# A change to a kernel

A Trainium2 kernel in raw Bass. Each change is traced through the code before it is run; then its result is given, and at the end why.

## The inputs

From the reference program:

~~~python
D_MODEL = 2048
BATCH = 1
SEQ = 256
DEPTH = 1
GLA_HEADS = 4
GLA_DK = 256
GLA_DV = 512
GLA_GATE_RANK = 16
GLA_GATE_TEMP = 16.0
GLA_CHUNK = 64
DSA_HEADS = 16
DSA_HEAD_DIM = 128
IDX_HEADS = 16
IDX_DIM = 64
DSA_TOPK = 256
DSA_QBLOCK = 128
MEM_LEN = 256
XATTN_HEADS = 4
XATTN_HEAD_DIM = D_MODEL // XATTN_HEADS
PEER_HEADS = 8
PEER_NKEYS = 128
PEER_NEXPERTS = PEER_NKEYS * PEER_NKEYS
PEER_KEY_DIM = 256
PEER_HALF = PEER_KEY_DIM // 2
PEER_TOPK = 16
PEER_BLOCK = 64
ROPE_THETA = 10000.0
RMS_EPS = 1e-6
IN_WIDTHS = (
    GLA_HEADS * GLA_DK,
    GLA_HEADS * GLA_DK,
    GLA_HEADS * GLA_DV,
    GLA_HEADS * GLA_DV,
    GLA_GATE_RANK,
    DSA_HEADS * DSA_HEAD_DIM,
    DSA_HEAD_DIM,
    DSA_HEAD_DIM,
    IDX_HEADS * IDX_DIM,
    IDX_DIM,
    IDX_HEADS,
    D_MODEL,
    D_MODEL,
)
IN_DIM = sum(IN_WIDTHS)
kernel_name = "hybrid_gla_dsa_peer_block"
_drawn_inputs = setup_inputs
def setup_inputs(seed: int = 0) -> dict:
    key = jax.random.key(seed)
    ks = jax.random.split(key, 24)
    f32 = jnp.float32
    D = D_MODEL
    L = DEPTH
    def nrm(k, shape, scale):
        return jax.random.normal(k, shape, f32) * scale
    def gain(k, shape):
        return 1.0 + 0.02 * jax.random.normal(k, shape, f32)
    return {
        "x": nrm(ks[0], (BATCH, SEQ, D), 1.0),
        "mem": nrm(ks[1], (BATCH, MEM_LEN, D), 1.0),
        "positions": jnp.broadcast_to(jnp.arange(SEQ, dtype=jnp.int32), (BATCH, SEQ)),
        "norm_mix_g": gain(ks[2], (L, D)),
        "w_in": nrm(ks[3], (L, D, IN_DIM), D ** -0.5),
        "gla_gate_w2": nrm(ks[4], (L, GLA_GATE_RANK, GLA_HEADS * GLA_DK), GLA_GATE_RANK ** -0.5),
        "gla_gate_b": nrm(ks[5], (L, GLA_HEADS * GLA_DK), 0.1),
        "gla_head_norm_g": gain(ks[6], (L, GLA_HEADS, GLA_DV)),
        "w_proj_gla": nrm(ks[7], (L, GLA_HEADS * GLA_DV, D), (GLA_HEADS * GLA_DV) ** -0.5),
        "w_proj_dsa": nrm(ks[8], (L, DSA_HEADS * DSA_HEAD_DIM, D), (DSA_HEADS * DSA_HEAD_DIM) ** -0.5),
        "w_out": nrm(ks[9], (L, D, D), D ** -0.5),
        "norm_x_g": gain(ks[10], (L, D)),
        "norm_mem_g": gain(ks[11], (L, D)),
        "w_xq": nrm(ks[12], (L, D, XATTN_HEADS * XATTN_HEAD_DIM), D ** -0.5),
        "w_xk": nrm(ks[13], (L, D, XATTN_HEADS * XATTN_HEAD_DIM), D ** -0.5),
        "w_xv": nrm(ks[14], (L, D, XATTN_HEADS * XATTN_HEAD_DIM), D ** -0.5),
        "w_xo": nrm(ks[15], (L, XATTN_HEADS * XATTN_HEAD_DIM, D), (XATTN_HEADS * XATTN_HEAD_DIM) ** -0.5),
        "norm_ffn_g": gain(ks[16], (L, D)),
        "peer_wq": nrm(ks[17], (L, D, PEER_HEADS * PEER_KEY_DIM), D ** -0.5),
        "peer_sub_keys": nrm(ks[18], (L, PEER_HEADS, 2, PEER_NKEYS, PEER_HALF), PEER_HALF ** -0.5),
        "peer_u": nrm(ks[19], (L, PEER_NEXPERTS, D), D ** -0.5),
        "peer_v": nrm(ks[20], (L, PEER_NEXPERTS, D), 0.5),
        "norm_final_g": gain(ks[21], (D,)),
    }
def setup_inputs(seed=0):
    import zlib
    import numpy as np
    out = dict(_drawn_inputs(seed))
    spreads = {}
    factors = {'gla_head_norm_g': 2.787,
     'norm_x_g': 4.819,
     'norm_mem_g': 3.886,
     'norm_final_g': 7.622,
     'norm_ffn_g': 5.867}
    for name, (base, spread) in spreads.items():
        noise = np.random.default_rng([zlib.crc32(name.encode()), seed]).standard_normal(out[name].shape)
        drawn = base * np.exp(spread * noise) if base else spread * noise
        out[name] = jnp.asarray(drawn.astype(out[name].dtype))
    for name, factor in factors.items():
        out[name] = (out[name] * factor).astype(out[name].dtype)
    return out
~~~

## The kernel

This version passes the check below. Parts that the changes do not touch are left out, as marked.

~~~python
from contextlib import ExitStack, contextmanager
import numpy as np
import concourse.bass as bass
from concourse import mybir
F32 = mybir.dt.float32
F32R = mybir.dt.float32r
I32 = mybir.dt.int32
U32 = mybir.dt.uint32
ALU = mybir.AluOpType
ACT = mybir.ActivationFunctionType
AX = mybir.AxisListType
P = 128
T = 256
TT = T // P
D = 2048
KT = D // P
# ... lines 17 to 20 left out
GLA_H, DK, DV, RANK = 4, 256, 512, 16
# ... lines 22 to 24 left out
XH, XD = 4, D // 4
PEER_H, NKEYS, PTOP = 8, 128, 16
GROUPS = TT * PEER_H
RING = 8
BATCH = 4
VCOLS = D // 2
# ... lines 31 to 39 stand in the diff
                  ("d_q", DSA_H * DH), ("d_k", DH), ("d_v", DH), ("i_q", IDX_H * IDX_D), ("i_k", IDX_D), ("i_w", IDX_H),
                  ("gate_a", D), ("gate_b", D)):
    COL[_name] = _at
    _at += _w
IN_DIM = _at
# ... lines 45 to 57 left out
C_IDENT = 0
C_MASK = P
C_COLS = C_MASK + P * len(LEVELS)
C_IOTA = C_COLS + 8
C_END = C_IOTA + NKEYS
# ... lines 63 to 86 left out
class Chain:
    def __init__(self, eng, sem, apart):
        self.eng, self.sem, self.apart, self.base, self.n = eng, sem, apart, 0, 0
    def __call__(self, *steps):
        for ins in steps:
            ins.then_inc(self.sem, 1)
            self.n += 1
        self.apart(self.sem, self.base + self.n)
    @contextmanager
    def loop(self, lo, hi, per):
        start = self.base + self.n
        with self.eng.Fori(lo, hi) as i:
            self.base, self.n = i * per + (start - lo * per), 0
            yield i
            assert self.n == per, f"the body has {self.n} chained steps, not {per}"
        self.base, self.n = start + (hi - lo) * per, 0
class Apart:
    def __init__(self, eng, met):
        self.eng, self.met, self.value = eng, met, eng.alloc_register("wait_value")
    def __call__(self, sem, value):
        if isinstance(value, int):
            wait(self.eng, sem, value)
        else:
            self.eng.reg_mov(self.value, value)
            self.eng.wait_ge(self.met, 1)
            self.eng.wait_ge(sem, self.value)
def wait(eng, sem, value):
    if not isinstance(value, int) or value > 0:
        eng.wait_ge(sem, value)
def hybrid_block(nc, a):
    ctx = ExitStack()
    sems = {}
    def sem(name):
        if name not in sems:
            sems[name] = ctx.enter_context(nc.semaphore(name))
        return sems[name]
    base = (nc.sbuf_base + 63) // 64 * 64
    K = 1024
    def sb(name, shape, at, dt=F32):
        return nc.alloc_sbuf_tensor_at("b_" + name, [P] + list(shape), dt, offset=base + int(at))[:]
    RAW, HI, LO, ACTV, ATTN, HT, SCR, MRG, WRK, SML = (0, 32 * K, 48 * K, 64 * K, 96 * K, 128 * K, 144 * K, 160 * K,
# ... lines 128 to 144 left out
    ROWS = DH + IDX_H + RANK
# ... lines 146 to 181 left out
    skN = sb("skN", [2 * PEER_H, P], MRG)
    skT = sb("skT", [2 * PEER_H, P], MRG + 8 * K)
    qp = sb("qp", [2, 2, T], MRG)
    sims = sb("sims", [GROUPS, 2, NKEYS], SCR)
    R = MRG + 4 * K
    sc = sb("sc", [2, NKEYS], R)
    sc2 = sb("sc2", [2, NKEYS], R + K)
    cand = sb("cand", [PTOP, PTOP], R + 2 * K)
    cand2 = sb("cand2", [PTOP, PTOP], R + 3 * K)
    u_ring = sb("u_ring", [RING, D], ACTV)
    u_first = sb("u_first", [RING // 2, D], RAW)
# ... lines 193 to 200 stand in the diff
    v_hi = sb("v_hi", [2, VCOLS], SCR, F32R)
    v_lo = sb("v_lo", [2, VCOLS], SCR + 8 * K, F32R)
    gfin = sb("gfin", [D], HT)
    consts = sb("consts", [C_END], SML)
    s1 = SML + 4 * ((C_END + 7) // 8 * 8)
# ... lines 206 to 214 left out
    isel_all = sb("isel_all", [2, GROUPS * PTOP], s1 + 4 * K + 384)
    w_all = sb("w_all", [GROUPS * PTOP], s1 + 6 * K + 384)
    turned = sb("turned", [3, T], SML + 4 * C_MASK)
# ... lines 218 to 223 left out
    tif = sb("tif", [2, PTOP], s0 + 256)
    cv = sb("cv", [PTOP], s0 + 384)
    ci = sb("ci", [PTOP], s0 + 448, U32)
    cpart = sb("cpart", [2, PTOP], s0 + 512, U32)
    cpartf = sb("cpartf", [2, PTOP], s0 + 640)
    s2 = s1 + 8 * K + 384
    negmax = sb("negmax", [8], s2)
    psums = sb("psums", [8], s2 + 32)
    prec = sb("prec", [8], s2 + 64)
    gsum = sb("gsum", [8], s2 + 96)
    stat = sb("stat", [8], s2 + 128)
# ... lines 235 to 241 stand in the diff
    ident = consts[:, C_IDENT:C_IDENT + P]
    def const(n):
        return consts[:, n:n + 1]
    def mask(n):
        return consts[:, C_MASK + n * P:C_MASK + (n + 1) * P]
    bank = [nc.alloc_psum_tensor(f"bank{n}", [P, 512], F32)[:] for n in range(8)]
# ... lines 248 to 257 left out
    def load_pair(sp, apart, p, sources):
        for c, (w, col) in enumerate(sources):
            rows = w.rearrange("(q k p) n -> q p k n", q=UQ, p=P)
            for q in range(UQ):
                apart(w_split, unit(p, c, q) - 2 * UQ + 1)
                sp.dma_start(raw[:, UQ * c + q], rows[q][:, :, bass.ds(col, CH)]).then_inc(w_landed[UQ * c + q], 16)
    def split_high(act, p, c):
        for q in range(UQ):
            act.wait_ge(w_landed[UQ * c + q], p * 16 + 16)
            wait(act, units_used, unit(p, c, q) - UQ + 1)
            act.activation(w_hi[:, q], raw[:, UQ * c + q], ACT.Copy).then_inc(w_high, 1)
# ... lines 269 to 272 left out
    def multiply(pe, p, c, hi, lo, tokens_out=False, operand=None):
        wait(pe, bank_free[c], p)
        for q in range(UQ):
# ... lines 276 to 278 left out
            for n in range(2):
                for k in range(UK):
                    kt = UK * q + k
                    for t, (x, w) in enumerate(((hi, w_hi), (lo, w_hi), (hi, w_lo))):
# ... lines 283 to 286 left out
                        mm = pe.matmul(proj[c][:, n], lhs, rhs, start=(q == 0 and n == 0 and k == 0 and t == 0),
# ... lines 288 to 305 left out
    def squares(eng, tag, src, quarters, on_activation=True):
# ... lines 307 to 321 left out
    def norm_root(act, tag):
        act.wait_ge(sem("norm_sums"), nth(NORMS, tag) + 1)
        act.activation(rstd, bank[6][:, 0:T], ACT.Sqrt, scale=1.0 / D, bias=const(EPSC)).then_inc(sem("norm_root"), 1)
    def norm_scale(dve, link, tag, src, row, quarters=range(4)):
        for q in quarters:
# ... lines 327 to 329 left out
            for k in range(4 * q, 4 * q + 4):
                ins = dve.scalar_tensor_tensor(out=scr[:, k], in0=src[:, k], scalar=gains[:, row + k:row + k + 1], in1=rstd,
                                               op0=ALU.mult, op1=ALU.mult)
            ins.then_inc(sem("normed"), 1)
    def normed(eng, tag, quarters=4):
        eng.wait_ge(sem("normed"), nth(NORMS, tag, 4) + quarters)
    def operand_high(act, tag, src, hi):
        for q in range(4):
            if tag in NORMS:
                normed(act, tag, q + 1)
            act.activation(hi[:, 4 * q:4 * q + 4], src[:, 4 * q:4 * q + 4], ACT.Copy).then_inc(sem("operand_high"), 1)
# ... lines 341 to 343 left out
    def operand_low(eng, tag, src, hi, lo, pool=False, quarters=range(4)):
# ... lines 345 to 355 left out
    TURNED = ("x", "mem")
    def turn_in(pe, tag, src, steps=range(8)):
        before = nth(TURNED, tag, 8)
        for j in steps:
            wait(pe, sem("copied_in"), before + j - 3 if j > 3 else 0)
            for k in range(2):
                for t in range(TT):
                    mm = pe.transpose(bank[2 + j % 4][:, k * T + t * P:k * T + (t + 1) * P],
                                      src[:, t, (2 * j + k) * P:(2 * j + k + 1) * P], ident)
            mm.then_inc(sem("turned_in"), 1)
    def copy_in(act, tag, dst, steps=range(8)):
        before = nth(TURNED, tag, 8)
        for j in steps:
            act.wait_ge(sem("turned_in"), before + j + 1)
            act.activation(dst[:, 2 * j:2 * j + 2], bank[2 + j % 4].rearrange("p (k t) -> p k t", k=2),
# ... lines 371 to 376 stand in the diff
        else:
            with eng.Fori(lo, hi) as i:
                body(i)
    FIRST_DQ, LAST_DQ = 2 * DQ, 2 * GB - 1
    def chunk_in(s, lo, hi):
        return not isinstance(s, int) or lo <= s <= hi
    u_landed = [sem(f"u_landed{s}") for s in range(RING)]
# ... lines 384 to 389 left out
    def _(sp):
        apart = Apart(sp, w_split)
# ... lines 392 to 401 left out
        def stream(first, lo, hi, w, col=0):
# ... lines 403 to 415 left out
        for first, name in ((XK, "w_xk"), (WO, "w_out"), (XV, "w_xv"), (XQ, "w_xq"), (XO, "w_xo"), (PQ, "peer_wq")):
            stream(first, 0, 4, square(name))
        sp.wait_ge(sem("dotted"), PEER_H * PTOP)
        sp.wait_ge(sem("seeded"), 1)
        v_rows = a["peer_v"][0]
        def load_values(b, first=False):
            for n in range(4 * BATCH):
                if not (first and n < 4):
                    apart(sem("v_split"), b * 4 * BATCH + (n - 3))
                rows = v_rows[bass.ds(b * 2 * BATCH * P + n // 2 * P, P)]
                sp.dma_start(v_raw[n % 4], rows[:, n % 2 * VCOLS:(n % 2 + 1) * VCOLS]).then_inc(v_landed[n % 4], 16)
        load_values(0, first=True)
        with sp.Fori(1, NKEYS // (2 * BATCH)) as b:
            load_values(b)
        sp.wait_ge(sem("v_split"), 2 * NKEYS - 2)
# ... lines 431 to 438 left out
    def _(pool):
        apart = Apart(pool, sem("keep_ready"))
# ... lines 441 to 455 left out
        pool.wait_ge(sem("cross_scored"), XH)
        pool.dma_start(skN, a["peer_sub_keys"][0].rearrange("h s n d -> n (h s) d")).then_inc(sem("keys_landed"), 16)
        operand_low(pool, "h3", scr, att_hi, att_lo, pool=True)
        normed(pool, "h3")
        pool.wait_ge(sem("h_rows"), 8)
# ... lines 461 to 467 stand in the diff
            pool.tensor_copy(stage_idx[:, slot], idx_all[:, bass.ds(g * PTOP, PTOP)]).then_inc(sem("idx_staged"), 1)
            apart(sem("idx_staged"), g + 1)
            for k in range(PTOP):
                if early and k == 0:
                    pool.wait_ge(units_used, unit(PQ, 0))
                if early and k == RING // 2:
                    pool.wait_ge(w_split, unit(END, 0))
                if early and k == RING + RING // 2:
                    pool.wait_ge(units_used, unit(END, 0))
                if not early or k >= RING:
                    apart(sem("dotted"), g * PTOP + (k - RING + 1))
# ... lines 479 to 529 stand in the diff
            w = spread[:, :, b * BATCH:(b + 1) * BATCH].rearrange("p a i t -> p i a t")
            hi, lo = (x[:, slot].rearrange("p i (a t) -> p i a t", a=TT) for x in (e_hi, e_lo))
# ... lines 532 to 538 stand in the diff
        pool.wait_ge(sem("first_split"), 1)
        pool.wait_ge(sem("e_split"), first - 1)
        pool.wait_ge(sem("idx_staged"), GROUPS)
        for phase in range(4):
            steps = sorted([(8 * j, "batch", first + 6 * phase + j + 1) for j in range(6)] +
                           [(3 * k - 5, "row", k) for k in range(PTOP)])
            for _, what, k in steps:
                if what == "batch":
                    split_weights(k, k % 2)
                else:
                    n = phase * PTOP + k
                    wait(pool, sem("late_used"), n - 1)
# ... lines 551 to 556 left out
    def _(act):
        act.dma_start(consts, a["consts"]).then_inc(sem("consts_landed"), 16)
        for dst, src in ((gain_rows[G_MIX:G_X], a["norm_mix_g"][0].rearrange("(k p) -> k p", p=P)),
# ... lines 560 to 565 left out
            act.dma_start(dst, src).then_inc(sem("gains_landed"), 16)
# ... lines 567 to 570 left out
        act.activation(gains, bank[7][:, 0:G_ROWS], ACT.Copy).then_inc(sem("gains_ready"), 1)
# ... lines 572 to 574 left out
        for n, tab in enumerate((sin_d, cos_d, sin_i, cos_i)):
            act.wait_ge(sem("angles"), n + 1)
            act.activation(tab, tab, ACT.Sin).then_inc(sem("tables"), 1)
        def swap_halves(src, w, done):
            for s in range(0, P, w):
                o = s ^ w
                ins = act.activation(swap[s:s + w, 0:src.shape[1]], src[o:o + w], ACT.Copy)
            ins.then_inc(done, 1)
        act.wait_ge(sem("small_done"), 3)
        operand_ready(act, "x")
        swap_halves(bank[2][:, 0:T].unsqueeze(1), IDX_D // 2, sem("small_swapped"))
# ... lines 586 to 597 left out
        def dsa_exp(j, par):
            for hh in range(2):
                n = 2 * par + hh
                act.wait_ge(sem("dsa_max"), j * 2 + hh + 1)
                for t, (lo, hi) in enumerate(((0, 1), (1, 3))):
                    ins = act.activation(probs[:, n, lo:hi], probs[:, n, lo:hi], ACT.Exp,
                                         bias=negmax[:, 2 * n + t:2 * n + t + 1], accum_out=psums[:, 2 * n + t:2 * n + t + 1])
# ... lines 605 to 644 left out
        def gate_step(first, gate_evac=sigmoid_gate):
# ... lines 646 to 656 left out
        act.activation(ge, ge, ACT.Exp, scale=-1.0).then_inc(sem("gate_exp"), 1)
        act.wait_ge(sem("gate_exp"), 1)
        act.activation(ge, ge, ACT.Ln, bias=1.0).then_inc(sem("gate_ln"), 1)
# ... lines 660 to 756 left out
        def cross_high(h):
            act.wait_ge(sem("cross_out"), h + 1)
            for n in range(2):
                ins = act.activation(act_hi[:, 4 * h + 2 * n:4 * h + 2 * n + 2], bank[6 + n].rearrange("p (e t) -> p e t", e=2),
# ... lines 761 to 782 left out
        for j in range(8):
            act.wait_ge(sem("rows_turned"), j + 1)
            act.activation(hN[:, j // 4, (j % 4) * 512:(j % 4 + 1) * 512], bank[2 + j % 4], ACT.Copy).then_inc(sem("h_rows"), 1)
# ... lines 786 to 798 left out
        act.activation(stat[:, 0:2], gsum[:, 0:2], ACT.Sqrt, scale=1.0 / D, bias=const(EPSC)).then_inc(sem("row_root"), 1)
        def peer_pair(p, i, last=False):
            def evac(p, c):
                multiplied(act, p, c)
                wait(act, sem("peer_scored"), i * 2 - 2 + c + 1)
                act.activation(qp[:, c], proj[c], ACT.Copy).then_inc(bank_free[c], 1)
# ... lines 805 to 810 left out
            for c in range(2):
                act.wait_ge(sem("peer_scored"), i * 2 + c + 1)
                view = bank[2 + c].rearrange("p (s t n) -> p s t n", s=2, t=TT)
                for t in range(TT):
                    dst = sims[:, bass.ds(i * 2 + (t * PEER_H + c), 1)].rearrange("p g s n -> p (g s) n")
                    ins = act.activation(dst, view[:, :, t], ACT.Copy)
                ins.then_inc(sem("sims_ready"), 1)
        act.wait_ge(sem("keys_ready"), 4)
# ... lines 819 to 834 stand in the diff
            act.activation(gelu, dots, ACT.Gelu_apprx_tanh).then_inc(sem("gelu_ready"), 1)
        def values_high(at, steps, first=False):
            for n in steps:
                act.wait_ge(v_landed[n % 4], at * 16 + (n // 4 + 1) * 16)
                if not (first and n < 2):
                    act.wait_ge(sem("v_high_used"), at * 4 + (n - 1))
                act.activation(v_hi[:, n % 2], v_raw[n % 4], ACT.Copy).then_inc(sem("v_high"), 1)
        peer_pair(PQ, 0)
        peer_pair(PQ + 1, 1)
        gate_exp(0)
        peer_pair(PQ + 2, 2)
        gate_exp(1)
        peer_pair(PQ + 3, 3, last=True)
        expert_gelu(0)
        gate_exp(2)
        gate_exp(3)
# ... lines 851 to 871 stand in the diff
        values_high(4, range(16))
        for phase in range(4):
            with act.Fori(0, 4) as i:
                values_high(i * 3 + (LATE_UNIT // 4 + 12 * phase), range(12))
            if phase % 2 == 0:
                act.wait_ge(sem("late_dots"), 2 * phase + 4)
                act.activation(gelu, dots, ACT.Gelu_apprx_tanh).then_inc(sem("gelu_ready"), 1)
        with act.Fori(14, 16) as b:
            values_high(b * 4, range(16))
        for n in (0, 1, 4, 5, 2, 3, 6):
            act.wait_ge(sem("v_used"), 2 * NKEYS - 1 + n % 4 // 2)
            ins = act.activation(hN[:, n // 4, n % 4 * 512:(n % 4 + 1) * 512], bank[n], ACT.Square, accum_out=gsum[:, n:n + 1])
        ins.then_inc(sem("out_squares"), 1)
        act.wait_ge(sem("out_summed"), 1)
        act.activation(stat[:, 6:8], stat[:, 6:8], ACT.Sqrt, scale=1.0 / D, bias=const(EPSC)).then_inc(sem("out_root"), 1)
    @block.tensor
    def _(pe):
        pe.wait_ge(sem("consts_landed"), 16)
# ... lines 890 to 893 left out
        pe.transpose(bank[7][:, 0:G_ROWS], gain_rows[0:G_ROWS], ident[0:G_ROWS, 0:G_ROWS]).then_inc(sem("gains_turned"), 1)
# ... lines 895 to 899 left out
        def small(out, lhs, rhs):
            for k in range(KT):
                normed(pe, "x", k // 4 + 1)
                mm = pe.matmul(out, lhs(k), rhs(k), start=(k == 0), stop=(k == KT - 1))
# ... lines 904 to 906 left out
        for t in range(TT):
            mm = small(bank[4][:, t * ROWS:(t + 1) * ROWS], lambda k: scr[:, k, t * P:(t + 1) * P],
                       lambda k: small_w[:, k, 2 * P:])
        mm.then_inc(sem("small_done"), 1)
        operand_ready(pe, "x")
        def index_scores(s):
            if s == 0:
                pe.wait_ge(sem("small_roped"), 2)
                pe.wait_ge(sem("small_copied"), 1)
                for t in range(TT):
                    mm = pe.transpose(bank[7][0:RANK, t * P:(t + 1) * P], low_rows[:, t], ident)
# ... lines 918 to 1044 left out
        def run(first, lo, hi, hi_op, lo_op, tokens_out=False):
# ... lines 1046 to 1058 left out
        def cross_logits(h):
            pe.wait_ge(bank_free[1], XQ + h + 1)
            for t in range(TT):
                for k in range(4):
                    mm = pe.matmul(bank[2 + h % 2][:, t * T:(t + 1) * T], qx[:, h % 2, k, t * P:(t + 1) * P], kcT[:, 4 * h + k],
                                   start=(k == 0), stop=(k == 3))
            mm.then_inc(sem("cross_scored"), 1)
        def cross_turn(h):
            pe.wait_ge(sem("cross_probs"), h + 1)
            for m in range(2):
                for t in range(TT):
                    mm = pe.transpose(bank[4 + h % 2][:, m * T + t * P:m * T + (t + 1) * P], px[:, h % 2, t, m * P:(m + 1) * P],
                                      ident)
            mm.then_inc(sem("cross_turned"), 1)
        def cross_values(h):
            pe.wait_ge(sem("cross_probsT"), h + 1)
            wait(pe, sem("cross_operand"), h)
            for e in range(4):
                for m in range(2):
                    o = h * XD + e * P
                    mm = pe.matmul(bank[6 + e // 2][:, (e % 2) * T:(e % 2 + 1) * T], vcN[:, m, o:o + P], pxT[:, h % 2, m],
# ... lines 1080 to 1099 left out
        def turn_rows(steps):
            for j in steps:
# ... lines 1102 to 1104 left out
                for k in range(4):
                    mm = pe.transpose(bank[2 + j % 4][:, k * P:(k + 1) * P], hT[:, (j % 4) * 4 + k, t * P:(t + 1) * P], ident)
                mm.then_inc(sem("rows_turned"), 1)
        turn_rows(range(8))
        norm_sum(pe, "h3")
        for g in range(2 * PEER_H):
            if g % 4 == 0:
                pe.wait_ge(sem("h_rows"), 5 + g // 4)
            mm = pe.transpose(bank[2 + g // 4][:, (g % 4) * P:(g % 4 + 1) * P], skN[:, g], ident)
            if g % 4 == 3:
                mm.then_inc(sem("keys_turned"), 1)
        def peer_pair(i):
# ... lines 1117 to 1120 left out
            for c in range(2):
                pe.wait_ge(bank_free[c], i + PQ + 1)
                wait(pe, sem("sims_ready"), i * 2 + c - 1)
                for s in range(2):
                    for t in range(TT):
                        o = (s * TT + t) * NKEYS
                        mm = pe.matmul(bank[2 + c][:, o:o + NKEYS], qp[:, c, s, t * P:(t + 1) * P],
                                       skT[:, bass.ds(i * 4 + 2 * c + s, 1)].rearrange("p g n -> p (g n)"), start=True, stop=True)
                mm.then_inc(sem("peer_scored"), 1)
# ... lines 1130 to 1158 stand in the diff
                               skip_group_check=True)
            return mm
        def values(b, first=False, last=False):
            for n in range(4 * BATCH):
                if first and n == 0:
                    pe.wait_ge(sem("first_split"), 1)
                elif n % (2 * BATCH) == 0:
                    pe.wait_ge(sem("e_split"), b * 2 + n // (2 * BATCH))
                pe.wait_ge(sem("v_split"), b * 4 * BATCH + n + 1)
                slot, i, v = n // (2 * BATCH), n // 2 % BATCH, n % 2
                for parts, x, done in (((e_hi, e_lo), v_hi, "v_high_used"), ((e_hi,), v_lo, "v_used")):
                    for t in range(TT):
                        for e in parts:
                            for m in range(2):
                                mm = pe.matmul(bank[4 * t + 2 * v + m], e[:, slot, i, t * P:(t + 1) * P],
                                               x[:, v, m * 512:(m + 1) * 512], start=False,
                                               stop=(last and n >= 4 * BATCH - 2 and x is v_lo), skip_group_check=True)
# ... lines 1176 to 1191 stand in the diff
            values(b)
        pe.wait_ge(sem("late_used"), 4 * PTOP)
        for n in range(4):
            pe.matmul(bank[4 + n], ident, late_sum[:, n * 512:(n + 1) * 512], start=False, stop=False, skip_group_check=True)
        values(NKEYS // (2 * BATCH) - 1, last=True)
    @block.vector
    def _(dve):
        link = Chain(dve, sem("vector_step"), Apart(dve, sem("ones_ready")))
# ... lines 1200 to 1220 left out
        dve.wait_ge(sem("tables"), 4)
        for tab, sgn in ((sin_d, SGN_D), (sin_i, SGN_I)):
            link(dve.tensor_scalar(tab, tab, const(sgn), None, ALU.mult))
        def rope(src, n, cos_t, sin_t, out, done, bank_done=None):
            wide = [P, n, T]
            ins = dve.tensor_tensor(rot[:, 0:n], src, cos_t.unsqueeze(1).broadcast_to(wide), ALU.mult)
            if bank_done is not None:
                ins.then_inc(bank_done, 1)
# ... lines 1229 to 1231 left out
        rope(bank[2][:, 0:T].unsqueeze(1), 1, cos_i, sin_i, kiT.unsqueeze(1), sem("small_roped"))
        dve.wait_ge(sem("small_swapped"), 2)
        rope(bank[3][:, 0:T].unsqueeze(1), 1, cos_d, sin_d, kdT.unsqueeze(1), sem("small_roped"))
        def index_add(s):
            if s == 0:
                dve.wait_ge(sem("small_copied"), 1)
            for h in range(4 * s, 4 * s + 4):
                dve.wait_ge(sem("idx_relued"), h + 1)
                wait(dve, sem("idx_added"), h)
                for t, (lo, hi) in enumerate(((0, P), (P, 3 * P))):
                    w = idx_w[:, t, h:h + 1]
                    if h == 0:
                        ins = dve.tensor_scalar(score[:, lo:hi], relu[:, 0, lo:hi], w, None, ALU.mult)
                    else:
                        ins = dve.scalar_tensor_tensor(out=score[:, lo:hi], in0=relu[:, h % 2, lo:hi], scalar=w,
# ... lines 1247 to 1431 left out
        def run(first, lo, hi, evac=None):
# ... lines 1433 to 1504 left out
        def route(g):
            at = bass.ds(g * PTOP, PTOP)
            link(dve.tensor_copy(sc, sims[:, bass.ds(g, 1)].rearrange("p g s n -> p (g s) n")))
            top16(*[(tv[:, s], ti[:, s], sc[:, s], sc2[:, s]) for s in range(2)])
            wait(dve, sem("gate_exped"), g)
# ... lines 1510 to 1522 left out
            dve.scalar_tensor_tensor(out=idx_all[:, at], in0=isel_all[:, 0, at], scalar=float(NKEYS), in1=isel_all[:, 1, at],
                                     op0=ALU.mult, op1=ALU.add).then_inc(sem("routed"), 1)
            dve.wait_ge(sem("gate_exped"), g + 1)
            link(dve.reciprocal(stat[:, 5:6], stat[:, 5:6]))
            link(dve.tensor_scalar(gates_all[:, at], egate, stat[:, 5:6], None, ALU.mult))
        def dot_rows(g, t):
            for k in range(PTOP):
                dve.wait_ge(u_landed[k % RING], g * 32 + (k // RING + 1) * 16)
                u = row_tile(k, first=isinstance(g, int) and g == 0)
                dve.tensor_tensor_reduce(u, u, xnN[:, t], 1.0, 0.0, ALU.mult, ALU.add, dots[:, k:k + 1]
                                         ).then_inc(sem("dotted"), 1)
        def weigh(g):
# ... lines 1535 to 1554 stand in the diff
                if not (first and n < 2):
                    dve.wait_ge(sem("v_used"), at * 4 + (n - 1))
                dve.tensor_tensor(v_lo[:, n % 2], v_raw[n % 4], v_hi[:, n % 2].bitcast(F32), ALU.subtract
                                  ).then_inc(sem("v_split"), 1)
        def late_rows(g, phase):
            with dve.Fori(0, 4) as i:
                for k in range(4):
                    at = i * 3 + (LATE_UNIT // 4 + 12 * phase)
                    values_low(at, (3 * k,))
                    dve.wait_ge(sem(f"late_landed{k % 2}"), i * 32 + (phase * 128 + k // 2 * 16 + 16))
                    row = late_row[k % 2]
# ... lines 1566 to 1568 left out
                    else:
                        dve.wait_ge(sem("late_used"), i * 4 + (phase * PTOP + k))
# ... lines 1571 to 1573 left out
                    if phase % 2 == 0 and k == 3:
                        dve.wait_ge(sem("late_used"), i * 4 + (phase * PTOP + 4))
                        dve.tensor_copy(dots[:, bass.ds(i * 4, 4)], late_dots).then_inc(sem("late_dots"), 1)
# ... lines 1577 to 1590 left out
        dve.wait_ge(sem("sims_ready"), PEER_H)
# ... lines 1592 to 1596 left out
            route(g + 3)
            weigh(g)
        with link.loop(8, EARLY - 1, ROUTE_PER) as g:
            dot_rows(g, 1)
            route(g + 3)
# ... lines 1602 to 1611 stand in the diff
        dve.tensor_tensor(lo, spread[:, :, 0:BATCH].rearrange("p a i t -> p i a t"), hi.bitcast(F32), ALU.subtract
                          ).then_inc(sem("first_split"), 1)
        values_low(0, range(2, 16), first=True)
        values_low(4, range(16))
        for n, g in enumerate(LATE):
# ... lines 1617 to 1621 left out
            dve.wait_ge(sem("weights_ready"), g + 1)
# ... lines 1623 to 1625 left out
        dve.wait_ge(sem("v_used"), 2 * NKEYS)
# ... lines 1627 to 1657 left out
~~~

## The check

Each version is built for the chip and then run in the instruction-level simulator with its race detector on. The run must end, and the outputs must be finite and agree with the reference within bounds. A version can fail by a data race, a semaphore race, a deadlock, NaN or inf, wrong values, a read of memory that it has not written, or a refusal by the build. The simulator fills memory that was never written with NaN and refuses most reads of bytes that still belong to an earlier tile. The race detector takes semaphore waits and drains, with what follows from them, as order. Queue order serves between TensorE's matmuls and transposes, except in the row-tile case below; on another engine it does not order a compute instruction's write after an earlier compute instruction's read, whatever the distance. It also counts as data races, when nothing orders them, two engines on one PSUM bank and 32-partition quadrant, reads included; two matmuls from different row tiles of one tiling mode into one bank and quadrant; and two Pool instructions in which different Q7 cores both read or both write the same 16 partitions, the cores being counted from each operand's start partition. A wait on an engine's compute instruction covers its earlier compute instructions. Most reads of SBUF or PSUM bytes last written under another tensor's name are refused, padding included.

## Change 1, to the kernel above

~~~diff
--- before.py
+++ after.py
@@ -31,9 +31,11 @@
 LATE = (GROUPS - 2, GROUPS - 1)
 EARLY = LATE[0]
 LATE_UNIT = 32
-ALONE = 6
-PLACES = 8
-SPREAD = 16
+UNIT = 4
+UNITS = T // UNIT
+KEPT = 8
+COLS = 6
+ROWS_HELD = 2
 COL = {}
 _at = 0
 for _name, _w in (("g_q", GLA_H * DK), ("g_k", GLA_H * DK), ("g_v", GLA_H * DV), ("g_r", GLA_H * DV), ("g_low", RANK),
@@ -193,8 +195,9 @@
     spread = sb("spread", [TT, NKEYS, P], RAW)
     late_row = [sb(f"late_row{n}", [D], RAW + n * 64 * K) for n in range(2)]
     late_sum = sb("late_sum", [D], RAW + 8 * K)
-    row_hot = sb("row_hot", [RING, NKEYS], MRG)
-    col_hot = sb("col_hot", [SPREAD, NKEYS], MRG + 8 * K)
+    row_hot = sb("row_hot", [ROWS_HELD, UNIT, NKEYS], MRG)
+    col_ring = sb("col_ring", [COLS, UNIT, NKEYS], MRG + 4 * K)
+    col_kept = sb("col_kept", [KEPT, UNIT, NKEYS], SCR)
     e_hi = sb("e_hi", [2, BATCH, T], MRG, F32R)
     e_lo = sb("e_lo", [2, BATCH, T], MRG + 8 * K, F32R)
     v_raw = [sb(f"v_raw{n}", [VCOLS], (HT if n < 2 else WRK + 4 * K) + n % 2 * 4 * K + n // 2 * 4 * K) for n in range(4)]
@@ -235,7 +238,6 @@
     egate = sb("egate", [PTOP], s2 + 160)
     dots = sb("dots", [PTOP], s2 + 224)
     gelu = sb("gelu", [PTOP], s2 + 288)
-    stage_place = sb("stage_place", [3, SPREAD], s2 + 672)
     late_dots = sb("late_dots", [4], s2 + 864)
     stage_idx = sb("stage_idx", [4, PTOP], s2 + 416, U32)
     assert base + s2 + 880 <= nc.sbuf_usable_end
@@ -371,6 +373,17 @@
                            ACT.Copy).then_inc(sem("copied_in"), 1)
     def row_tile(k, first=False):
         return u_first[:, k - RING // 2] if first and RING // 2 <= k < RING else u_ring[:, k % RING]
+    def col_at(u):
+        first = UNITS // 2
+        if u < first:
+            return col_ring[:, 2 + u % (COLS - 2)]
+        return col_kept[:, u - first] if u < first + KEPT else col_ring[:, (u - first - KEPT) % COLS]
+    def cols_of(maker):
+        rest = range(UNITS // 2 + KEPT, UNITS)
+        pool = [u for u in rest if (u - UNITS // 2) % 4 != 3]
+        if maker == "pool":
+            return pool
+        return [u for u in range(UNITS) if u not in pool]
     def over(eng, lo, hi, body):
         if hi - lo == 1:
             body(lo)
@@ -461,7 +474,7 @@
         for t in range(TT):
             pool.dma_start(xnN[:, t], a["norm_ffn_g"][0].partition_broadcast(P)).then_inc(sem("ffn_gain_landed"), 16)
         u_rows = a["peer_u"][0]
-        def gather_rows(g, slot, early=False, chunk=None):
+        def gather_rows(g, slot, early=False):
             pool.wait_ge(sem("routed"), g + 1)
             if not early:
                 apart(sem("dotted"), g * PTOP + (1 - RING))
@@ -479,51 +492,27 @@
                 pool.indirect_dma_start(row_tile(k, early), None, u_rows,
                                         bass.IndirectOffsetOnAxis(ap=stage_idx[:, slot, k:k + 1], axis=0)
                                         ).then_inc(u_landed[k % RING], 16)
-                if chunk is not None and k % 4 == 3:
-                    if k > PTOP // 2:
-                        mark_places(chunk + 1, (chunk + 1) * SPREAD, part=k // 4 - 2)
-                    elif not isinstance(g, int) or g > PEER_H:
-                        mark_places(chunk, chunk * SPREAD, part=k // 4 + 2)
-        def mark_places(c, before, count=SPREAD, part=None):
-            if not part:
-                if isinstance(c, int) and c % PEER_H == 0:
-                    pool.wait_ge(sem("tables_turned"), c // PEER_H + 1)
-                apart(sem("places_marked"), before)
-                apart(sem("rows_marked"), before if count == SPREAD else ALONE * SPREAD)
-                pool.tensor_copy(stage_place, turned[:, :, bass.ds(c * SPREAD, SPREAD)]).then_inc(sem("place_staged"), 1)
-                apart(sem("place_staged"), c + 1)
-            for k in range(count) if part is None else range(4 * part, 4 * part + 4):
-                if not isinstance(c, int) or c > 0:
-                    apart(sem("token_spread"), c * SPREAD + (k + 1 - SPREAD))
-                pool.tensor_scalar(col_hot[:, k], consts[:, C_IOTA:], stage_place[:, 1, k:k + 1], None, ALU.is_equal
-                                   ).then_inc(sem("places_marked"), 1)
-                if count == SPREAD:
-                    if not isinstance(c, int) or c > 0 or k >= RING:
-                        apart(sem("token_spread"), c * SPREAD + (k + 1 - RING))
-                    pool.tensor_scalar(row_hot[:, k % RING], consts[:, C_IOTA:], stage_place[:, 0, k:k + 1],
-                                       stage_place[:, 2, k:k + 1], ALU.is_equal, ALU.mult).then_inc(sem("rows_marked"), 1)
+        def pool_cols():
+            pool.wait_ge(sem("tables_turned"), 2)
+            for u in cols_of("pool"):
+                pool.wait_ge(sem("unit_spread"), max(UNITS // 2, u - COLS + 1))
+                for k in range(UNIT):
+                    at = UNIT * u + k
+                    ins = pool.tensor_scalar(col_at(u)[:, k], consts[:, C_IOTA:], turned[:, 1, at:at + 1], None, ALU.is_equal)
+                ins.then_inc(sem("cols_by_pool"), 1)
         gather_rows(0, 0, early=True)
         pool.wait_ge(sem("sims_ready"), PEER_H)
         gather_rows(1, 1)
         with pool.Fori(1, 4) as i:
             for s in range(2):
                 gather_rows(i * 2 + s, s)
-        gather_rows(8, 0, chunk=-1)
-        gather_rows(9, 1, chunk=0)
-        with pool.Fori(0, 2) as i:
-            for n in range(2):
-                gather_rows(i * 2 + (10 + n), n, chunk=i * 2 + (1 + n))
-        for part in (2, 3):
-            mark_places(ALONE - 1, (ALONE - 1) * SPREAD, part=part)
-        def marked(c):
-            return c * PLACES + ALONE * (SPREAD - PLACES)
+        with pool.Fori(4, EARLY // 2) as i:
+            for s in range(2):
+                gather_rows(i * 2 + s, s)
         pool.wait_ge(sem("routed"), GROUPS)
         for n, g in enumerate(LATE):
             pool.tensor_copy(stage_idx[:, 2 + n], idx_all[:, g * PTOP:(g + 1) * PTOP]).then_inc(sem("idx_staged"), 1)
-        for c in range(ALONE, PEER_H + 1):
-            mark_places(c, marked(c), PLACES)
-        with pool.Fori(PEER_H + 1, GROUPS) as c:
-            mark_places(c, marked(c), PLACES)
+        pool_cols()
         def split_weights(b, slot):
             if b > 1:
                 apart(sem("v_used"), (b - 1) * 2 * BATCH)
@@ -532,7 +521,7 @@
             pool.tensor_copy(hi, w).then_inc(sem("e_high"), 1)
             apart(sem("e_high"), b)
             pool.tensor_tensor(lo, w, hi.bitcast(F32), ALU.subtract).then_inc(sem("e_split"), 1)
-        pool.wait_ge(sem("spread_copied"), T // 4)
+        pool.wait_ge(sem("spread_copied"), UNITS)
         first = LATE_UNIT // (2 * BATCH)
         for b in range(1, first + 1):
             split_weights(b, b % 2)
@@ -819,16 +808,39 @@
         def gate_exp(g):
             act.wait_ge(sem("cands_ready"), g + 1)
             act.activation(egate, cv, ACT.Exp, bias=stat[:, 4:5], accum_out=stat[:, 5:6]).then_inc(sem("gate_exped"), 1)
-        def spread_out(c, t):
-            for m in range(SPREAD // 4):
-                act.wait_ge(sem("token_spread"), c * SPREAD + 4 * m + 4)
-                act.activation(spread[:, t, :, bass.ds(c * SPREAD + (4 * m - t * P), 4)].rearrange("p i t -> p t i"),
-                               bank[m % 2].rearrange("p (t i) -> p t i", t=4),
-                               ACT.Copy).then_inc(sem("spread_copied"), 1)
-        def turned_tables(t):
-            act.wait_ge(sem("tables_in_bank"), t + 1)
-            act.activation(turned[:, :, t * P:(t + 1) * P], bank[0][:, 0:3 * P].rearrange("p (n t) -> p n t", n=3), ACT.Copy
+        def copy_unit(u):
+            act.wait_ge(sem("unit_spread"), u + 1)
+            t, at = divmod(UNIT * u, P)
+            act.activation(spread[:, t, :, at:at + UNIT].rearrange("p i t -> p t i"),
+                           bank[u % 2].rearrange("p (t i) -> p t i", t=UNIT), ACT.Copy).then_inc(sem("spread_copied"), 1)
+        apart_hot = Chain(act, sem("hot_step"), Apart(act, sem("consts_landed")))
+        def distance(out, table, u):
+            for k in range(UNIT):
+                at = UNIT * u + k
+                ins = act.activation(out[:, k], consts[:, C_IOTA:], ACT.Abs, scale=-1.0, bias=turned[:, table, at:at + 1])
+            return ins
+        def make_cols(u):
+            apart_hot(distance(col_at(u), 1, u))
+            act.activation(col_at(u), col_at(u), ACT.Relu, scale=-1.0, bias=1.0).then_inc(sem("cols_by_act"), 1)
+        def make_unit(u):
+            row = row_hot[:, u % ROWS_HELD]
+            wait(act, sem("unit_spread"), u - ROWS_HELD + 1)
+            apart_hot(distance(row, 0, u), distance(col_at(u), 1, u))
+            act.activation(col_at(u), col_at(u), ACT.Relu, scale=-1.0, bias=1.0).then_inc(sem("cols_by_act"), 1)
+            apart_hot(act.activation(row, row, ACT.Relu, scale=-1.0, bias=1.0))
+            for k in range(UNIT):
+                at = UNIT * u + k
+                ins = act.activation(row[:, k], row[:, k], ACT.Copy, scale=turned[:, 2, at:at + 1])
+            ins.then_inc(sem("rows_by_act"), 1)
+            if u > 0:
+                copy_unit(u - 1)
+        def turn_over(n, tables):
+            act.wait_ge(sem("tables_in_bank"), n + 1)
+            lo, hi = tables
+            at = slice(0, P) if n == 0 else slice(P, T)
+            act.activation(turned[:, lo:hi, at], bank[0][:, 0:(hi - lo) * P].rearrange("p (n t) -> p n t", n=hi - lo), ACT.Copy
                            ).then_inc(sem("tables_turned"), 1)
+            act.wait_ge(sem("tables_turned"), n + 1)
         def expert_gelu(g):
             act.wait_ge(sem("dotted"), g * PTOP + PTOP)
             wait(act, sem("weights_ready"), g)
@@ -851,21 +863,31 @@
         with act.Fori(1, 8) as g:
             expert_gelu(g)
             gate_exp(g + 3)
-        turned_tables(0)
-        with act.Fori(8, EARLY - 1) as g:
-            expert_gelu(g)
-            gate_exp(g + 3)
-            spread_out(g - 8, 0)
+        turn_over(0, (0, 3))
+        made = 0
+        for g in range(7, EARLY - 1):
+            if g > 7:
+                expert_gelu(g)
+                gate_exp(g + 3)
+            for u in range(made, min(made + (4 if g == 7 else 6), UNITS // 2)):
+                make_unit(u)
+                made = u + 1
+        copy_unit(UNITS // 2 - 1)
+        turn_over(1, (0, 2))
+        act.wait_ge(sem("routed"), GROUPS)
+        for u in range(UNITS // 2, UNITS // 2 + KEPT):
+            make_cols(u)
         expert_gelu(EARLY - 1)
-        spread_out(EARLY - 1 - 8, 0)
-        for c in range(ALONE, PEER_H):
-            spread_out(c, 0)
-        turned_tables(1)
-        with act.Fori(8, GROUPS - 1) as c:
-            spread_out(c, 1)
+        turn_over(2, (2, 3))
+        mine = [u for u in cols_of("act") if u >= UNITS // 2 + KEPT]
+        for u in range(UNITS // 2, UNITS):
+            ahead = u + COLS - 2
+            if ahead in mine:
+                act.wait_ge(sem("unit_spread"), max(UNITS // 2, ahead - COLS + 1))
+                make_cols(ahead)
+            copy_unit(u)
         values_high(0, range(2), first=True)
-        spread_out(GROUPS - 1, 1)
-        act.wait_ge(sem("spread_copied"), T // 4)
+        act.wait_ge(sem("spread_copied"), UNITS)
         act.activation(e_hi[:, 0].rearrange("p i (a t) -> p i a t", a=TT),
                        spread[:, :, 0:BATCH].rearrange("p a i t -> p i a t"), ACT.Copy).then_inc(sem("first_high"), 1)
         values_high(0, range(2, 16), first=True)
@@ -1130,29 +1152,28 @@
         peer_pair(0)
         with pe.Fori(1, 4) as i:
             peer_pair(i)
-        def turn_tables(t):
-            pe.wait_ge(sem("weights_ready"), min((t + 1) * PEER_H, EARLY))
-            wait(pe, sem("spread_copied"), t * P // 4)
-            for n, src in enumerate((isel_all[:, 0], isel_all[:, 1], w_all)):
-                mm = pe.transpose(bank[0][:, n * P:(n + 1) * P], src[:, t * P:(t + 1) * P], ident)
+        def turn_tables(n, tables, t, copied):
+            wait(pe, sem("spread_copied"), copied)
+            for k, src in enumerate(tables):
+                mm = pe.transpose(bank[0][:, k * P:(k + 1) * P], src[:, t * P:(t + 1) * P], ident)
             mm.then_inc(sem("tables_in_bank"), 1)
-            pe.wait_ge(sem("tables_turned"), t + 1)
-        def spread_weights(c, first=False, shared=False):
-            for k in range(SPREAD):
-                if k % 4 == 0 and not (first and k < 8):
-                    pe.wait_ge(sem("spread_copied"), c * (SPREAD // 4) + (k // 4 - 1))
-                if not shared:
-                    pe.wait_ge(sem("places_marked"), c * SPREAD + k + 1)
-                elif k < PLACES:
-                    pe.wait_ge(sem("places_marked"), c * PLACES + (ALONE * (SPREAD - PLACES) + k + 1))
-                elif k % 4 == 0:
-                    pe.wait_ge(sem("more_places"), c * ((SPREAD - PLACES) // 4) + ((k - PLACES) // 4 + 1 - ALONE * (SPREAD - PLACES) // 4))
-                if shared:
-                    pe.wait_ge(sem("rows_ready"), c * SPREAD + (k + 1 - ALONE * SPREAD))
-                else:
-                    pe.wait_ge(sem("rows_marked"), c * SPREAD + k + 1)
-                pe.matmul(bank[k // 4 % 2][:, k % 4 * P:(k % 4 + 1) * P], col_hot[:, k], row_hot[:, k % RING], start=True,
-                          stop=True).then_inc(sem("token_spread"), 1)
+            pe.wait_ge(sem("tables_turned"), n + 1)
+        def spread_unit(u):
+            by_act, by_pool = cols_of("act"), cols_of("pool")
+            if u >= 2:
+                pe.wait_ge(sem("spread_copied"), u - 1)
+            if u in by_act:
+                pe.wait_ge(sem("cols_by_act"), by_act.index(u) + 1)
+            else:
+                pe.wait_ge(sem("cols_by_pool"), by_pool.index(u) + 1)
+            if u < UNITS // 2:
+                pe.wait_ge(sem("rows_by_act"), u + 1)
+            else:
+                pe.wait_ge(sem("rows_by_vector"), u + 1 - UNITS // 2)
+            for k in range(UNIT):
+                mm = pe.matmul(bank[u % 2][:, k * P:(k + 1) * P], col_at(u)[:, k], row_hot[:, u % ROWS_HELD, k], start=True,
+                               stop=True)
+            mm.then_inc(sem("unit_spread"), 1)
         def seed(banks):
             for n in banks:
                 mm = pe.matmul(bank[n], ident, hN[:, n // 4, n % 4 * 512:(n % 4 + 1) * 512], start=True, stop=False,
@@ -1176,16 +1197,17 @@
                     mm.then_inc(sem(done), 1)
         pe.wait_ge(sem("sims_ready"), PEER_H)
         seed(range(2, 8)).then_inc(sem("seeded"), 1)
-        turn_tables(0)
-        spread_weights(0, first=True)
-        with pe.Fori(1, ALONE) as c:
-            spread_weights(c)
-        with pe.Fori(ALONE, PEER_H) as c:
-            spread_weights(c, shared=True)
-        turn_tables(1)
-        with pe.Fori(8, GROUPS) as c:
-            spread_weights(c, shared=True)
-        pe.wait_ge(sem("spread_copied"), T // 4)
+        pe.wait_ge(sem("weights_ready"), PEER_H)
+        turn_tables(0, (isel_all[:, 0], isel_all[:, 1], w_all), 0, 0)
+        for u in range(UNITS // 2):
+            spread_unit(u)
+        pe.wait_ge(sem("routed"), GROUPS)
+        turn_tables(1, (isel_all[:, 0], isel_all[:, 1]), 1, UNITS // 2)
+        pe.wait_ge(sem("weights_ready"), EARLY)
+        turn_tables(2, (w_all,), 1, UNITS // 2)
+        for u in range(UNITS // 2, UNITS):
+            spread_unit(u)
+        pe.wait_ge(sem("spread_copied"), UNITS)
         seed(range(2))
         values(0, first=True)
         with pe.Fori(1, NKEYS // (2 * BATCH) - 1) as b:
@@ -1535,20 +1557,13 @@
             at = bass.ds(g * PTOP, PTOP)
             dve.wait_ge(sem("gelu_ready"), g + 1)
             dve.tensor_tensor(w_all[:, at], gelu, gates_all[:, at], ALU.mult).then_inc(sem("weights_ready"), 1)
-        def mark_rows(c):
-            if isinstance(c, int):
-                dve.wait_ge(sem("tables_turned"), c // PEER_H + 1)
-            for k in range(SPREAD):
-                if k == PLACES:
-                    dve.wait_ge(sem("token_spread"), c * SPREAD)
-                    for j in range(PLACES, SPREAD, 4):
-                        dve.tensor_tensor(col_hot[:, j:j + 4], consts[:, C_IOTA:].unsqueeze(1).broadcast_to([P, 4, NKEYS]),
-                                          turned[:, 1, bass.ds(c * SPREAD + j, 4)].unsqueeze(2).broadcast_to([P, 4, NKEYS]),
-                                          ALU.is_equal).then_inc(sem("more_places"), 1)
-                dve.wait_ge(sem("token_spread"), c * SPREAD + (k + 1 - RING))
-                token = bass.ds(c * SPREAD + k, 1)
-                dve.tensor_scalar(row_hot[:, k % RING], consts[:, C_IOTA:], turned[:, 0, token], turned[:, 2, token],
-                                  ALU.is_equal, ALU.mult).then_inc(sem("rows_ready"), 1)
+        def mark_rows(u):
+            dve.wait_ge(sem("unit_spread"), max(UNITS // 2, u - ROWS_HELD + 1))
+            for k in range(UNIT):
+                at = UNIT * u + k
+                ins = dve.tensor_scalar(row_hot[:, u % ROWS_HELD, k], consts[:, C_IOTA:], turned[:, 0, at:at + 1],
+                                        turned[:, 2, at:at + 1], ALU.is_equal, ALU.mult)
+            ins.then_inc(sem("rows_by_vector"), 1)
         def values_low(at, steps, first=False):
             for n in steps:
                 dve.wait_ge(sem("v_high"), at * 4 + n + 1)
@@ -1602,10 +1617,9 @@
             weigh(g)
         dot_rows(EARLY - 1, 1)
         weigh(EARLY - 1)
-        for c in range(ALONE, PEER_H + 1):
-            mark_rows(c)
-        with dve.Fori(9, GROUPS) as c:
-            mark_rows(c)
+        dve.wait_ge(sem("tables_turned"), 3)
+        for u in range(UNITS // 2, UNITS):
+            mark_rows(u)
         values_low(0, range(2), first=True)
         dve.wait_ge(sem("first_high"), 1)
         hi, lo = (x[:, 0].rearrange("p i (a t) -> p i a t", a=TT) for x in (e_hi, e_lo))
~~~

### Trace

1. Hunks in diff order.
 - Constants: `ALONE/PLACES/SPREAD` go; `UNIT=4`, `UNITS=64`, `KEPT=8`, `COLS=6`, `ROWS_HELD=2` come.
 - SBUF: `row_hot` [2,4,128] at MRG, `col_ring` [6,4,128] at MRG+4K, `col_kept` [8,4,128] at SCR; `stage_place` goes.
 - Helpers `col_at`, `cols_of`.
 - Pool: `gather_rows` loses `chunk`, `mark_places` goes, `pool_cols` comes.
 - ACT: `copy_unit`, `distance`, `make_cols`, `make_unit`, `turn_over`, with the main sequence unrolled.
 - PE: `turn_tables` in three calls, `spread_unit` on banks 0 and 1.
 - DVE: `mark_rows(u)` for u 32..63.
 - Semaphores: six go (`places_marked`, `rows_marked`, `place_staged`, `token_spread`, `more_places`, `rows_ready`) and six come (`unit_spread`, `cols_by_act`, `cols_by_pool`, `rows_by_act`, `rows_by_vector`, `hot_step`).

2. Sizes. A unit is 4*128*4 = 2 KiB. `row_hot` covers MRG..+4K, `col_ring` MRG+4K..+16K, `col_kept` SCR..+16K. The span from SCR to MRG is 16K, so `col_kept` ends exactly at MRG. `col_ring` ends where the old `col_hot` ended.

3. Does `col_ring` hit routing scratch? `sc`, `sc2`, `cand`, `cand2` fill MRG+4K..+8K, which are ring slots 0 and 1. For u<32 `col_at` gives `2 + u % 4`, slots 2..5, MRG+8K..+16K. Slots 0 and 1 first appear at u=40 and 41, made by Pool after `pool.wait_ge(sem("routed"), GROUPS)`. The `routed` increment sits on `idx_all`, after the scratch reads. What follows it in `route` touches only `stat`, `egate` and `gates_all`. No overlap.

4. Earlier tenants of the rest: `qp` at MRG and `skT` at MRG+8K are read by PE up to `peer_scored` 8. ACT itself waits for that in the last `peer_pair`, before `make_unit(0)`. `sims` fills SCR; ACT waits `routed` 16 before `make_cols(32)`, and every `sims` copy is chained before that. Both are ordered.

5. First half on ACT. `made` goes 0→4 at g=7, then 10, 16, 22, 28, 32 at g=8..12, so all 32 are made. `expert_gelu` runs for 8..12 and `gate_exp` for 11..15, none lost or doubled. In unit u the row wait is `unit_spread >= u-1`, so unit u-2, holder of slot u%2, has been read; the column slot held u-4, also covered. For u=0,1 the wait vanishes and the slots have no earlier unit.

6. ACT same-engine dependencies. `apart_hot(distance(row...), distance(col...))` increments on the last instruction of each group, and a wait covers earlier ones. The column Relu follows that wait. The row Relu is chained, then the Copy with scale follows a wait on it. `turned` is read after `act.wait_ge(sem("tables_turned"), n + 1)`. `Chain` has integer bases here, so `Apart` uses plain waits: 3 per `make_unit`, 1 per `make_cols`. No read-after-write is open.

7. Values. Abs(-iota + index), then Relu(1 - distance), gives 1 at equality and 0 for any other integer. Copy multiplies by the weight, as the old `is_equal, mult` did. By the Trainium skill's ScalarE page, scale and bias may each be an immediate or a per-partition pointer, and Abs and Relu sit in every table set. `Ln, bias=1.0` already uses an immediate 1.0. The skill says Copy gets its own operand handling without forbidding a pointer scale; this stays a small risk.

8. First-half PE. `spread_unit(0)`: column count 1, row count 1, bank 0. `spread_unit(2)`: `spread_copied >= 1`, so unit 0 has left bank 0. ACT makes unit u, then copies u-1; PE needs only copy u-2 for u. No cycle. ACT reads bank (u-1)%2 while PE writes u%2. At u=31 ACT copies 30, then `copy_unit(31)` brings the count to 32.

9. Tables. PE waits `weights_ready` 8, transposes three tables into bank 0 and waits `tables_turned` 1. The second call needs `routed` 16 and `spread_copied` 32, so bank 0 is free. ACT has already done `gate_exp(15)`, so `route(15)` is not held up by it. The third call waits `weights_ready` 14; ACT reaches `expert_gelu(13)` before `turn_over(2)`, and DVE's `weigh(13)` needs only that. Writes go to `turned[:, 0:2, 128:256]` then `[:, 2:3, ...]`, the second disjoint from Pool's reads of table 1. `w_all` columns 224..255 are not yet weighed, exactly as at the old `min(..., EARLY)`; their initialisation is in left-out lines.

10. Is u_ring overwritten early? `spread` with t=1 is bytes 64K..128K, the ring's bytes. `copy_unit(32)` follows `expert_gelu(13)`, which waits `dotted` 224, every ring dot. The t=0 half covers `u_first`, whose last dots were awaited by `expert_gelu(0)`.

11. Second-half makers. Pool makes 40,41,42,44,45,46,...,62; ACT makes 32..39, then 43,47,...,63.
 - PE uses `by_act.index(u)+1`: u=32→33, u=43→41, matching ACT's increment order. Pool's u=40→1, u=44→4.
 - Pool u=40 waits 35, u=46 (slot 0) waits 41, so unit 40 has been read. u=42 (slot 2) waits 37, past first-half users.
 - ACT at u=39 makes 43 after a wait for 38; slot 3's first-half user is long read. At u=43 it makes 47, slot 1, after 42, so unit 41 is read. At u=59 it makes 63 after 58.
 - The wait `ahead-5` is u-1, already reached by `copy_unit(u-1)`; PE cannot need 43 before ACT's step 39. Pool depends only on units at least six behind. No deadlock.

12. Rows on DVE. u=32,33 wait 32, so the last ACT-made rows 30 and 31 are read. u=34 waits 33, u=63 waits 62. `rows_by_vector` reaches 32 and PE asks `u+1-32`, at most 32. All 128 partitions start at zero, so no quadrant issue arises. `tables_turned` 3 precedes the weight read.

13. Handover. `values_high(0, range(2))` writes `v_hi` over `col_kept` units 32..35 after ACT has waited `unit_spread` 64. `v_lo` waits on `v_high`. `e_hi` slot 0 over `row_hot` waits `spread_copied` 64; Pool waits the same, and DVE's `e_lo` follows `first_high`. PE seeds banks 0 and 1 after `spread_copied` 64.

14. Gathers. 0, 1, then 2..7, then `Fori(4, 7)` gives 8..13. Slot s equals g%2 throughout, `dotted` waits remain inside, and `idx_staged` totals 14+2 = 16 for the later wait. Removed semaphores have no printed waiter left.

15. Weighing. No race, cycle or wrong count is found in the printed lines. The riskiest new access is the ring's slots 0 and 1 over routing scratch, closed by `2 + u % (COLS - 2)` and `pool.wait_ge(sem("routed"), GROUPS)`. Remaining risk is the builder's view of Copy with a pointer scale, and the left-out lines. The forecast is a pass.

Verdict before the run: it passes the check (chance of passing: 86 in 100).

### Result

The version passed the check. It also gave the right result on a Trainium2 chip.

## Why change 1 passed

A near version failed with a data race:

~~~text
RaceCondition: Single-core race (core 0)
READ(b_spread_116) without proper synchronization with prior op WRITE(b_spread_116) which is Activation instruction #1471, but this READ is only synchronized with Activation instructions through #1470.
Prior Instruction I-5643 : ACT Activation wait:S[unit_spread]>=63 out=[dt.float32@b_spread_116_set+16504:[[32768, 128], [1, 4], [128, 128]]] in=[dt.float32@bank0_set:[[512, 128], [1, 512]], 0, 1, 0] func=ActivationFunctionType.Copy  update:S[spread_copied]++1
[cut]
~~~

From that version to this one:

~~~diff
--- before.py
+++ after.py
@@ -888,4 +888,5 @@
             copy_unit(u)
         values_high(0, range(2), first=True)
+        act.wait_ge(sem("spread_copied"), UNITS)
         act.activation(e_hi[:, 0].rearrange("p i (a t) -> p i a t", a=TT),
                        spread[:, :, 0:BATCH].rearrange("p a i t -> p i a t"), ACT.Copy).then_inc(sem("first_high"), 1)
~~~

The easiest break is ACT reading what it has just written. `copy_unit(62)` and `copy_unit(63)` fill the last columns of `spread`, and the `e_hi` activation soon reads `spread[:, :, 0:BATCH]` over all 256 tokens. By the message, queue order on ACT does not order that read. The ScalarE pages do not state this rule, but the VectorE page reports stale same-engine reads, a ScalarE accumulator output among them.

In this version `act.wait_ge(sem("spread_copied"), UNITS)` stands before the read and needs all 64 copies.

The near version lacks that line. Its message shows a write with `unit_spread>=63` from `bank0` at element offset 16504. That is 16384 + 120, token 248, so `copy_unit(62)`. ACT's last wait on PE, `unit_spread` 64, brings only what PE had waited for; the `v_landed` waits in `values_high` after it concern loads and bring no copies. `spread_unit(63)` waits for `spread_copied` 62, so it covers units 0 to 61. The copies of units 62 and 63 stay open. The part of the message shown does not print the reader. It is the `e_hi` activation: the added wait stands directly before it, Pool waits for `spread_copied` 64 itself, and DVE's read waits for `first_high`, which covers every earlier ACT compute instruction.

Elsewhere the counts hold: each ring slot is rewritten only after `unit_spread` has passed its previous unit. Slots 0 and 1, over the routing scratch, are first written after `routed` reaches 16.

The trace in hindsight. The forecast was right. Step 13 reached the deciding line: `e_hi` "waits `spread_copied` 64". It used the wait for the write over `row_hot`, and did not say that ACT needs it to read its own last `spread` copies. Step 15 ranked ring slots 0 and 1 as riskiest instead. Step 6 miscounts: `make_unit` has three chained steps but only two waits, since each `apart_hot` call waits once; its conclusion stands. Step 7's doubt about Copy with a pointer scale is settled by the pass and the right chip result. The left-out initialisation of `w_all` in step 9 is settled as far as this check sees. Step 3 leaned on `route` lines that are partly left out.

To carry over. When the last ScalarE writes to a buffer are followed by a ScalarE read of it, look for a wait that covers those writes, on their own semaphore as here or on a later ScalarE compute instruction's, or an explicit drain. A wait that comes back through TensorE may cover only the copies TensorE itself needed, here all but the last two.
